# A change to a kernel

A Trainium2 kernel in raw Bass. Each change is traced through the code before it is run; then its result is given, and at the end why.

## The inputs

From the reference program:

~~~python
D_MODEL = 1024
BATCH = 1
SEQ = 256
DEPTH = 1
DEC_BATCH = 8
DEC_SEQ = 4
PAST_LEN = 2048
PAGE_SIZE = 128
HEAD_DIM = 64
ROPE_DIM = HEAD_DIM // 4
ROPE_THETA = 500000.0
SWA_Q_HEADS = 8
SWA_KV_HEADS = 2
SWA_WINDOW = 128
DIL_PAIRS = ((128, 1), (512, 4), (2048, 16))
DIL_KV_HEADS = 4
DIL_Q_HEADS = DIL_KV_HEADS * len(DIL_PAIRS)
DIL_MAX_WINDOW = 2048
MEM_TOKENS = 256
MEM_HEADS = 4
N_BRANCHES = 3
N_EXPERTS = 32
TOP_K = 4
D_FF = D_MODEL
SWIGLU_LIMIT = 7.0
SWIGLU_ALPHA = 1.702
BLOCK = 128
MOE_BLOCK = 128
RMS_EPS = 1e-5
IN_SPLITS = (SWA_Q_HEADS * HEAD_DIM, SWA_KV_HEADS * HEAD_DIM, SWA_KV_HEADS * HEAD_DIM,
             DIL_Q_HEADS * HEAD_DIM, DIL_KV_HEADS * HEAD_DIM, DIL_KV_HEADS * HEAD_DIM,
             MEM_HEADS * HEAD_DIM, N_BRANCHES * D_MODEL)
IN_WIDTH = sum(IN_SPLITS)
kernel_name = 'hybrid_swa_dilated_mem_moe_step'
_drawn_inputs = setup_inputs
def setup_inputs(seed: int = 0) -> dict:
    key = jax.random.key(seed)
    ks = jax.random.split(key, 26)
    f32 = jnp.float32
    def nrm(k, shape, scale):
        return jax.random.normal(k, shape, f32) * scale
    def gain(k, shape):
        return 1.0 + 0.05 * jax.random.normal(k, shape, f32)
    d = D_MODEL
    la = min(SWA_WINDOW, PAST_LEN)
    lb = min(DIL_MAX_WINDOW, PAST_LEN)
    kva = (DEPTH, DEC_BATCH, la, SWA_KV_HEADS, HEAD_DIM)
    kvb = (DEPTH, DEC_BATCH, lb, DIL_KV_HEADS, HEAD_DIM)
    kvm = (DEPTH, DEC_BATCH, MEM_TOKENS, MEM_HEADS, HEAD_DIM)
    wa = SWA_Q_HEADS * HEAD_DIM
    wb = DIL_KV_HEADS * HEAD_DIM
    wc = MEM_HEADS * HEAD_DIM
    return {
        'x_prompt': nrm(ks[0], (BATCH, SEQ, d), 1.0),
        'x_sample': nrm(ks[1], (DEC_BATCH, DEC_SEQ, d), 1.0),
        'cache_swa_k': nrm(ks[2], kva, 1.0),
        'cache_swa_v': nrm(ks[3], kva, 1.0),
        'cache_dil_k': nrm(ks[4], kvb, 1.0),
        'cache_dil_v': nrm(ks[5], kvb, 1.0),
        'cache_mem_k': nrm(ks[6], kvm, 1.0),
        'cache_mem_v': nrm(ks[7], kvm, 1.0),
        'mem_prompt': nrm(ks[8], (BATCH, MEM_TOKENS, d), 1.0),
        'norm_attn': gain(ks[9], (DEPTH, d)),
        'norm_mem': gain(ks[10], (DEPTH, d)),
        'w_in': nrm(ks[11], (DEPTH, d, IN_WIDTH), d ** -0.5),
        'w_mem_kv': nrm(ks[12], (DEPTH, d, 2 * wc), d ** -0.5),
        'sinks': nrm(ks[13], (DEPTH, SWA_Q_HEADS), 0.5),
        'w_br_a': nrm(ks[14], (DEPTH, wa, d), wa ** -0.5),
        'w_br_b': nrm(ks[15], (DEPTH, wb, d), wb ** -0.5),
        'w_br_c': nrm(ks[16], (DEPTH, wc, d), wc ** -0.5),
        'w_out': nrm(ks[17], (DEPTH, d, d), d ** -0.5),
        'norm_ffn': gain(ks[18], (DEPTH, d)),
        'w_router': nrm(ks[19], (DEPTH, d, N_EXPERTS), d ** -0.5),
        'b_router': nrm(ks[20], (DEPTH, N_EXPERTS), 0.01),
        'w_gate_up': nrm(ks[21], (DEPTH, N_EXPERTS, d, 2 * D_FF), d ** -0.5),
        'b_gate_up': nrm(ks[22], (DEPTH, N_EXPERTS, 2 * D_FF), 0.01),
        'w_down': nrm(ks[23], (DEPTH, N_EXPERTS, D_FF, d), D_FF ** -0.5),
        'b_down': nrm(ks[24], (DEPTH, N_EXPERTS, d), 0.01),
        'norm_final': gain(ks[25], (d,)),
    }
def setup_inputs(seed=0):
    import zlib
    import numpy as np
    out = dict(_drawn_inputs(seed))
    spreads = {}
    factors = {'sinks': 8.0, 'b_gate_up': 8.0, 'b_down': 8.0}
    for name, (base, spread) in spreads.items():
        noise = np.random.default_rng([zlib.crc32(name.encode()), seed]).standard_normal(out[name].shape)
        drawn = base * np.exp(spread * noise) if base else spread * noise
        out[name] = jnp.asarray(drawn.astype(out[name].dtype))
    for name, factor in factors.items():
        out[name] = (out[name] * factor).astype(out[name].dtype)
    return out
~~~

## The kernel

This version passes the check below. Parts that the changes do not touch are left out, as marked.

~~~python
from contextlib import ExitStack
import numpy as np
import concourse.bass as bass
from concourse import mybir
F32 = mybir.dt.float32
BF16 = mybir.dt.bfloat16
I32 = mybir.dt.int32
U32 = mybir.dt.uint32
ALU = mybir.AluOpType
ACT = mybir.ActivationFunctionType
AX = mybir.AxisListType
P = 128
D = 1024
KC = D // P
SEQ = 256
NB_S, NQ_S = 8, 4
NS = NB_S * NQ_S
# ... lines 18 to 22 left out
TT = SEQ + NS
WIN_A = 128
GROUPS = ((128, 1), (512, 4), (2048, 16))
NE = 32
TOPK = 4
BT = 64
NOV = (TT * TOPK) // BT
NBLK = NE + NOV
# ... lines 31 to 36 left out
LB, LA, LM = 2048, 128, 256
# ... lines 38 to 41 left out
def constants():
# ... lines 43 to 60 left out
    before = new_i <= i[:, None]
# ... lines 62 to 79 left out
    put("iota_slot", np.broadcast_to(np.arange(BT) + 1, (P, BT)))
    put("iota_e", np.broadcast_to(np.arange(NE), (P, NE)))
    put("e_base", np.broadcast_to(np.arange(NE) * BT + 1, (P, NE)))
    put("kmod", np.broadcast_to((p % NE)[:, None], (P, BT)))
# ... lines 84 to 91 left out
def lay_params(gain_rows, sinks, b_router, w_router):
    return np.ascontiguousarray(np.concatenate([
        gain_rows.reshape(3, KC, P).transpose(2, 0, 1).reshape(P, 3 * KC),
# ... lines 95 to 97 left out
        w_router.reshape(KC, P, NE).transpose(1, 0, 2).reshape(P, KC * NE),
        gain_rows[2].reshape(4, P, 2).transpose(1, 0, 2).reshape(P, KC)], 1), dtype=np.float32)
NPARAM = 3 * KC + 8 + 2 + NE + KC * NE + KC
CONST_AT = constants()[1]
NCONST = sum(n for _, n in CONST_AT.values())
def build(nc, d):
    es = ExitStack()
    with es:
        def sb(name, cols, dt=F32):
            return es.enter_context(nc.sbuf_tensor(name, [P, cols], dt))[:, :]
        def sem(name):
            return es.enter_context(nc.semaphore(name))
        SLOT = 2048
        ring = sb("ring", 12 * SLOT)
        cst = sb("cst", NCONST)
# ... lines 113 to 125 stand in the diff
        def const(name, n=P):
            a, w = CONST_AT[name]
            return cst[0:n, a:a + w]
        ident = const("ident")
        wblk = [ring[:, i * 2 * SLOT:(i + 1) * 2 * SLOT].rearrange("p (k n) -> p k n", n=512) for i in (0, 1)]
        aux = ring[:, 4 * SLOT:8 * SLOT]
# ... lines 132 to 140 left out
        gate_area = ring[:, 8 * SLOT:12 * SLOT]
        gT = gate_area[:, 0:24 * TT].rearrange("p (m t) -> p m t", t=TT)
        mem_tok = gate_area[:, 0:2 * D].rearrange("p (t n) -> p t n", n=D)
        memT = gate_area[:, 2 * D:4 * D].rearrange("p (k t) -> p k t", t=2 * P)
# ... lines 145 to 148 left out
        x_v = x_tok.rearrange("p (t n) -> p t n", n=D)
        h_v = h_tok.rearrange("p (t n) -> p t n", n=D)
        oT = h_tok[:, 0:8 * TT].rearrange("p (k t) -> p k t", t=TT)
        hT_v = hT.rearrange("p (k t) -> p k t", t=TT)
        kv = kv_tok.rearrange("p (t n) -> p t n", n=768)
        mkv = mkv_tok.rearrange("p (t n) -> p t n", n=512)
        qT_v = qT.rearrange("p (c t) -> p c t", t=TT)
        kT_v = kT.rearrange("p (c t) -> p c t", t=TT)
        mkT_v = mkT.rearrange("p (c t) -> p c t", t=LM)
        pT_s = probs[:, 0:11 * P].rearrange("p (c q) -> p c q", q=P)
        pT_n = probs[0:NS, 11 * P:14 * P].rearrange("p (c q) -> p c q", q=P)
        gain_v = params[:, 0:24].rearrange("p (g k) -> p g k", k=KC)
# ... lines 161 to 163 left out
        wrt_v = params[:, 34 + NE:34 + NE + KC * NE].rearrange("p (k e) -> p k e", e=NE)
        gain_pair = params[:, NPARAM - KC:NPARAM]
        bias_raw = [pT[:, 512 * i:512 * (i + 1)] for i in (0, 1)]
        bias_gu = mkv_tok[:, 0:1024].bitcast(BF16)
        b_dn = hT[0:NE, 0:D]
# ... lines 169 to 175 stand in the diff
        xTe = cring[:, 2240:2752].rearrange("p (q m) -> p q m", m=P)
        xg_sb = cring[:, 4040:4552]
        aTe = cring[:, 2752:3264].rearrange("p (q m) -> p q m", m=P)
        y2 = [cring[:, 3264:3776], pT[:, 384:896]]
# ... lines 180 to 189 left out
        out_dma copy_dma v_self zeros sumsq root rstd ssum_ready hn_v hn_done tr_done tr_evicted proj_done
        proj_evicted rope_done gate_done gate_evicted gates_ready
        scores_done stat_ready exp_done p_ready pt_done pt_evicted pv_done o_evicted
        qw_ready kt_done ktv_evicted kta_evicted s_scores_b s_scores_done s_stat s_exp s_p_ready s_pt_done s_pt_evicted s_ptv_evicted
        s_pv_done s_ob_ready s_tok_done s_toka_evicted s_tokb_evicted s_ot_done osel_ready ehot_ready bias_split kc2_in kc3_in s_o_evicted br_done merged wout_done x2_done xtr_done xtr_evicted rt_done rt_evicted rsum_done mask_ready rank_done
# ... lines 195 to 203 stand in the diff
        def wblk_ready(eng, i):
            eng.wait_ge(S[f"wblk{i % 2}_in"], 16 * sum(wblk_dmas[i % 2:i + 1:2]))
        def wait_wblk_used(eng, i):
            if i <= W_MEM:
                eng.wait_ge(S["proj_done"], min(3 * i + 3, 17))
            elif i in W_GATE:
# ... lines 210 to 217 left out
        def unit_shape(u):
            t, br, _ = units[u]
            nk = 2 * P if br == "c" or t == 1 else P
            return (3 if br == "b" else 4), nk
        def unit_probs(u):
            n, nk = unit_shape(u)
            return probs[:, (u % 2) * 1024:(u % 2) * 1024 + n * nk].rearrange("p (n k) -> p n k", k=nk)
# ... lines 225 to 227 left out
        def st(u, kind, n=4):
            return stat[:, 12 * u + 4 * kind:12 * u + 4 * kind + n]
        norm_st = stat[:, 180:204]
        s_st = stat[:, 204:256]
        def head_pair(src, t, pair):
            return src[0:NTOK[t], t, pair * P:(pair + 1) * P]
# ... lines 234 to 254 left out
        def tr_view(g):
            pieces, dst, _ = tr_groups[g]
# ... lines 257 to 273 left out
        SP = bank(0, 4)
        SC_B = SP[:, 0:NSM_B]
        SC_C = SP[:, NSM_B:NSM_B + LM]
        SC_A = SP[:, 1536:1536 + 2 * NSM_A].rearrange("p (v n) -> p v n", n=NSM_A)
        PR_B = s_probs[:, 0:NSM_B]
        PR_C = s_probs[:, NSM_B:NSM_B + LM]
        PR_A = s_probs[:, NSM_B + LM:NSM_B + LM + 2 * NSM_A].rearrange("p (v n) -> p v n", n=NSM_A)
        def sc_bank(n, t):
            if isinstance(n, int) and n < NPAIR:
                return (6, 4, 6)[t]
            return (0, 2, 6)[t]
        def selt_bank(n):
            return 6 if isinstance(n, int) and n == NPAIR else 4
# ... lines 287 to 315 left out
        r_tab = area(2170, NOV + NGRP).bitcast(I32)
        r_grp = area(2200, 4)
        r_top = area(2240, 3, 8)
        r_cut = area(2264, 3, NE)
# ... lines 320 to 325 stand in the diff
        GATES_FIRST = 4
        GATES_IN_VALUES = (1, 3, 5)
        def kt_bank(g):
            return bank(4 + g % 3)
        def gate_bank(m):
            return 6 if m in (1, 3, 18) else 7
        def evict_kt(eng, b, gi, copy, done):
# ... lines 333 to 336 left out
            copy(kTs2[b % 2][:, at:at + n], kt_bank(g)[:, 0:n]).then_inc(S[done], 1)
        @block.sync
        def _(sp):
# ... lines 340 to 346 left out
            def load_wblk(i):
                dst, s = wblk[i % 2], S[f"wblk{i % 2}_in"]
                if i >= 2:
                    wait_wblk_used(sp, i - 2)
                if i in W_QKV:
                    a, b = qkv_cols[i]
                    sp.dma_start(dst[:, :, 0:b - a], w_in[:, :, a:b]).then_inc(s, 16)
                elif i == W_MEM:
                    sp.dma_start(dst, d["w_mem_kv"][0].rearrange("(k p) n -> p k n", p=P)).then_inc(s, 16)
                elif i in W_GATE:
                    a = GATE0 + 512 * (i - 6)
                    sp.dma_start(dst, w_in[:, :, a:a + 512]).then_inc(s, 16)
                elif i in W_BR:
                    n = slice(512 * (i - 12), 512 * (i - 11))
                    a = d["w_br_a"][0].rearrange("(v j q) n -> v q j n", v=2, q=HD)
                    sp.dma_start(dst[0:64, 0:4, :], a[0][:, :, n]).then_inc(s, 16)
                    sp.dma_start(dst[64:128, 0:4, :], a[1][:, :, n]).then_inc(s, 16)
                    sp.dma_start(dst[:, 4:6, :], d["w_br_b"][0].rearrange("(m p) n -> p m n", p=P)[:, :, n]).then_inc(s, 16)
                    sp.dma_start(dst[:, 6:8, :], d["w_br_c"][0].rearrange("(m p) n -> p m n", p=P)[:, :, n]).then_inc(s, 16)
            copies = [(x, b) for x in ("k", "v") for b in range(NB_S)]
            def copy_cache():
                if copies:
                    x, b = copies.pop(0)
                    n = (LB - NQ_S) * 256
                    src = d[f"cache_dil_{x}"][0, b].rearrange("r h n -> (r h n)")[NQ_S * 256:]
                    dst = d[f"dil_{x}_s"][0, b].rearrange("r h n -> (r h n)")[0:n]
                    sp.dma_start(dst.rearrange("(a n) -> a n", a=64), src.rearrange("(a n) -> a n", a=64)) \
                        .then_inc(S["copy_dma"], 16)
            def load_cache(i):
                x, b = "kv"[i // NB_S], i % NB_S
                if i < NB_S:
                    s, sm = cslot[i % 2], S[f"kc{i % 2}_in"]
                    if i >= 2:
                        sp.wait_ge(S["kt_done"], 5 * (i - 1))
                else:
                    s, sm = vslot[b % 4], S[f"kc{b % 4}_in"]
                    if b < 2:
                        sp.wait_ge(S["kt_done"], 5 * (NB_S - 1 + b))
                    elif b == 2:
                        sp.wait_ge(S["s_scores_done"], 1)
                    elif b == 3:
# ... lines 388 to 398 left out
            def store_new_kv():
# ... lines 400 to 402 left out
                for x, (a, b) in (("k", (0, 128)), ("v", (384, 512))):
                    sp.dma_start(d[f"swa_{x}_p"][0, 0].rearrange("r h n -> r (h n)"), kv[:, 1, a:b]).then_inc(S["out_dma"], 16)
                    sp.dma_start(d[f"swa_{x}_s"][0].rearrange("b r h n -> b r (h n)")[:, LA - NQ_S:, :],
                                    kv[0:NS, 2, a:b]).then_inc(S["out_dma"], 16)
                    outs += 2
                for x, (a, b) in (("k", (128, 384)), ("v", (512, 768))):
                    sp.dma_start(d[f"dil_{x}_p"][0, 0].rearrange("(t p) h n -> p t (h n)", p=P), kv[:, 0:2, a:b]).then_inc(S["out_dma"], 16)
                    sp.dma_start(d[f"dil_{x}_s"][0].rearrange("b r h n -> b r (h n)")[:, LB - NQ_S:, :],
                                    kv[0:NS, 2, a:b]).then_inc(S["out_dma"], 16)
                    outs += 2
                for x, a in (("k", 0), ("v", 256)):
                    sp.dma_start(d[f"mem_{x}_p"][0, 0].rearrange("(t p) h n -> p t (h n)", p=P),
                                    mkv[:, :, a:a + 256]).then_inc(S["out_dma"], 16)
                    outs += 1
                assert 16 * outs == KV_OUT
            load_wblk(0)
            sp.dma_start(cst[:, P:], d["consts"][:, P:]).then_inc(S["cst_in"], 16)
            for i in range(1, 9):
                load_wblk(i)
                if i >= 2:
                    copy_cache()
            sp.wait_ge(S["tr_evicted"], TR_H + TR_Q)
# ... lines 425 to 435 stand in the diff
                dst = d[f"swa_{x}_s"][0].rearrange("b r h n -> b (r h n)")[:, 0:n]
                sp.dma_start(dst.rearrange("b (a n) -> b a n", a=16), src.rearrange("b (a n) -> b a n", a=16)) \
                    .then_inc(S["copy_dma"], 16)
            for i in range(2, 12):
                load_cache(i)
            load_wblk(12)
# ... lines 442 to 503 stand in the diff
                sp.dma_start(y_p[:, t, :], x_v[:, t, :]).then_inc(S["out_dma"], 16)
            sp.wait_ge(S["fin_done"], 3)
            for h in range(2):
                sp.dma_start(d["y_s"].rearrange("b i n -> (b i) n")[:, 512 * h:512 * h + 512], x_dec[NS * h:NS * h + NS, :]) \
                    .then_inc(S["out_dma"], 16)
            sp.wait_ge(S["out_dma"], KV_OUT + 64)
            sp.wait_ge(S["copy_dma"], 16 * (2 * NB_S + 2))
        @block.gpsimd
        def _(pool):
# ... lines 513 to 515 left out
            def load_bias(c):
                src = d["b_gate_up"][0][:, 512 * c:512 * c + 512]
                for part in range(3):
                    pool.dma_start(bias_raw[c % 2][NE * part:NE * part + NE, :], src).then_inc(S[f"bias{c % 2}_in"], 16)
            def split_bias(c):
                raw = bias_raw[c % 2]
                dst = bias_gu[:, 512 * c:512 * c + 512]
                done = 5 * c
                pool.wait_ge(S[f"bias{c % 2}_in"], 48 * (c // 2 + 1))
                pool.tensor_copy(dst[0:96, :], raw[0:96, :]).then_inc(S["bias_split"], 1)
                pool.wait_ge(S["bias_split"], done + 1)
                pool.tensor_tensor(raw[0:64, :], raw[0:64, :], dst[0:64, :], ALU.subtract).then_inc(S["bias_split"], 1)
                pool.wait_ge(S["bias_split"], done + 2)
                pool.tensor_copy(dst[0:64, :], raw[0:64, :]).then_inc(S["bias_split"], 1)
                pool.wait_ge(S["bias_split"], done + 3)
                pool.tensor_tensor(raw[0:32, :], raw[0:32, :], dst[0:32, :], ALU.subtract).then_inc(S["bias_split"], 1)
                pool.wait_ge(S["bias_split"], done + 4)
                pool.tensor_copy(dst[0:32, :], raw[0:32, :]).then_inc(S["bias_split"], 1)
                pool.wait_ge(S["bias_split"], done + 5)
            pool.wait_ge(S["pv_done"], NU)
            pool.wait_ge(S["out_dma"], KV_OUT)
# ... lines 537 to 545 left out
            pool.dma_start(g_final, d["norm_final"].unsqueeze(0).to_broadcast([P, D])).then_inc(S["gain_in"], 16)
            pool.wait_ge(S["x2_split"], 1)
            for h in range(2):
                pool.dma_start(g_final2[NS * h:NS * h + NS, :],
                               d["norm_final"].unsqueeze(0)[:, 512 * h:512 * h + 512].to_broadcast([NS, 512])) \
                    .then_inc(S["g2_in"], 16)
        @block.scalar
        def _(act_e):
            def sumsq_and_scale(src, dst, n_rows, col, junk):
# ... lines 555 to 562 left out
            for t in range(3):
                act_e.wait_ge(S[f"x{t}_in"], 16)
                sumsq_and_scale(x_v[0:NTOK[t], t, :], None, NTOK[t], t, h_v[0:NTOK[t], t, :])
                roots(t, t + 1, t + 1)
            def scale_rows(src, dst, rows, n):
                act_e.activation(dst, src, ACT.Copy, scale=norm_st[0:rows, 16 + n:17 + n]).then_inc(S["hn_done"], 1)
# ... lines 569 to 609 left out
            def evict_gate():
# ... lines 611 to 613 left out
                act_e.activation(gT[:, m, :], bank(gate_bank(m))[:, 0:TT], ACT.Copy).then_inc(S["gate_evicted"], 1)
# ... lines 615 to 636 left out
            def evict_pt(u):
# ... lines 638 to 640 left out
                src, dst = pt_view(u)
                act_e.activation(dst, src, ACT.Copy).then_inc(S["pt_evicted"], 1)
# ... lines 643 to 744 left out
            def evict_y(b, pair, odd):
                act_e.wait_ge(S["y_done"], b + 1)
                if odd == 0:
                    act_e.wait_ge(S["sc_done"], 3 * pair + 3)
# ... lines 749 to 751 left out
            def evict_selt(n):
                act_e.wait_ge(S["selt_done"], n + 1)
                if not isinstance(n, int) or n >= 1:
                    act_e.wait_ge(S["sc_done"], 3 * n)
                    act_e.activation(selT, bank(selt_bank(n))[:, 0:TT], ACT.Copy).then_inc(S["selt_evicted"], 1)
                else:
                    act_e.activation(gateT, bank(4)[0:NE, 0:TT], ACT.Copy).then_inc(S["selt_evicted"], 1)
# ... lines 759 to 762 left out
            act_e.activation(x_dec[NS:2 * NS, :], x_v[0:NS, 2, 512:1024], ACT.Copy).then_inc(S["x2_split"], 1)
            for b in range(1, NE):
# ... lines 765 to 773 left out
                if b == COUNT_AT:
                    act_e.wait_ge(S["tables"], 1)
                    n_pair = act_e.value_load(r_tab[0:1, NOV:NOV + 1], min_val=NPAIR, max_val=NBLK // 2)
# ... lines 777 to 779 left out
            with act_e.If(n_pair > NPAIR):
                with act_e.Fori(NPAIR, NBLK // 2, NGRP // 2) as g:
                    with act_e.If(g < n_pair):
                        for j in range(NGRP):
                            b, pair = 2 * g + j, g + j // 2
# ... lines 785 to 791 left out
            for t in range(3):
                act_e.wait_ge(S["sc_added"], 3 * n_pair + (t + 1))
# ... lines 794 to 796 left out
                else:
                    act_e.activation(h_v[0:64, 2, 0:512], x_dec, ACT.Square, accum_out=norm_st[0:64, 3:4]).then_inc(S["sumsq"], 1)
                    act_e.wait_ge(S["x2_sums"], 1)
                    roots(t, t + 1, 9 + t)
        @block.tensor
        def _(pe):
            def transposes(g):
                pieces, _, _ = tr_groups[g]
# ... lines 805 to 939 left out
            def k_transposes(b):
                pe.wait_ge(S[f"kc{b % 2}_in"], 96 * (b // 2 + 1))
                for gi in range(5):
# ... lines 943 to 945 left out
                    pieces, _ = kt_group(cslot[b % 2], gi)
# ... lines 947 to 950 left out
            for b in range(NB_S):
# ... lines 952 to 954 left out
                done = 5 * (b + 1)
                pe.wait_ge(S["ktv_evicted"], (done + 1) // 2)
                pe.wait_ge(S["kta_evicted"], done // 2)
# ... lines 958 to 1014 left out
            for b in range(NB_S):
                pe.wait_ge(S[f"kc{b % 4}_in"], 96 * (4 + b // 4 + 1) if b % 4 < 2 else 96 * (b // 4 + 1))
# ... lines 1017 to 1115 left out
            for n in range(2):
                pe.wait_ge(S[f"wo{n}_in"], 16)
# ... lines 1118 to 1167 left out
            def gather(b):
                pe.wait_ge(S["sel_ready"], b + 1)
                if not isinstance(b, int) or b >= 1:
                    pe.wait_ge(S["xg_evicted"], b)
                for t in range(3):
                    n = NTOK[t]
                    for h in range(2):
                        ins = pe.matmul(bank(6)[64 * h:64 * h + 64, :], sel[0:n, t, :],
                                        h_v[0:n, t, h * 512:(h + 1) * 512], start=(t == 0), stop=(t == 2),
                                        skip_group_check=True)
                ins.then_inc(S["gath_done"], 1)
            def x_transposes(b):
                pe.wait_ge(S["xg_evicted"], b + 1)
                if not isinstance(b, int) or b >= 1:
# ... lines 1182 to 1186 left out
            def sel_transposes(n):
                pe.wait_ge(S["selg_ready"], n + 1)
                if not isinstance(n, int) or n >= 1:
                    pe.wait_ge(S["sc_added"], 3 * n)
                for t in range(3):
                    r, tok = NTOK[t], slice(TOK0[t], TOK0[t] + NTOK[t])
                    if isinstance(n, int) and n == 0:
# ... lines 1194 to 1196 left out
                ins.then_inc(S["selt_done"], 1)
            def scatter(n, t):
                first = isinstance(n, int) and n == 0
                if t == 0:
                    pe.wait_ge(S["selt_evicted"], n + 1)
# ... lines 1202 to 1204 left out
                    else:
                        pe.wait_ge(S["y_evicted"], 4 * n - 1)
                        pe.wait_ge(S["sc_added"], 3 * n)
                elif t == 2 and sc_bank(n, 2) == sc_bank(n, 0):
                    pe.wait_ge(S["sc_added"], 3 * n + 1)
                r, tok = NTOK[t], slice(TOK0[t], TOK0[t] + NTOK[t])
                for h in range(2):
# ... lines 1212 to 1214 left out
                    ins = pe.matmul(out, gateT[:, tok] if first else selT[:, tok],
                                    b_dn[:, 512 * h:512 * h + 512] if first else y2[h], start=True, stop=True,
                                    skip_group_check=True)
                ins.then_inc(S["sc_done"], 1)
            def gate_up(b, gu0, one_hot):
                pe.wait_ge(S["xt_ready"], b + 1)
# ... lines 1221 to 1233 stand in the diff
                        if k == 0:
                            sel_transposes(b // 2)
                        elif k in (2, 4, 6):
                            scatter(b // 2, k // 2 - 1)
                for u in range(2):
                    for h in range(2):
                        ins = pe.matmul(bank(gu0 + u)[64 * h:64 * h + 64, :], one_hot,
                                        bias_gu[0:96, u * D + h * 512:u * D + (h + 1) * 512], start=False, stop=True,
                                        skip_group_check=True)
                ins.then_inc(S["gu_done"], 1)
            def a_transposes(b):
                pe.wait_ge(S["act_ready"], b + 1)
                if not isinstance(b, int) or b >= 1:
# ... lines 1247 to 1250 left out
                ins.then_inc(S["at_done"], 1)
            def down(b, j0, j1):
                if j0 == 0:
                    if not isinstance(b, int) or b >= 1:
# ... lines 1255 to 1268 stand in the diff
            x_transposes(0)
            pe.wait_ge(S["bias_split"], 20)
            pe.wait_ge(S["ehot_ready"], 1)
            gate_up(0, 0, expert_hot(0))
# ... lines 1273 to 1278 left out
            for b in range(1, NE):
                gate_up(b, 2 * (b % 2), expert_hot(b))
                if b % 2 == 1:
                    pe.wait_ge(S["sc_added"], 3 * (b // 2) + 2)
                a_transposes(b - 1)
                if b + 1 < NE:
                    if b % 2 == 1:
                        pe.wait_ge(S["sc_added"], 3 * (b // 2) + 3)
# ... lines 1287 to 1291 left out
                if b == COUNT_AT:
                    pe.wait_ge(S["tables"], 1)
                    n_pair = pe.value_load(r_tab[0:1, NOV:NOV + 1], min_val=NPAIR, max_val=NBLK // 2)
            a_transposes(NE - 1)
            down(NE - 1, 0, 2)
            sel_transposes(NPAIR)
            down(NE - 1, 2, 4)
            for t in range(3):
                scatter(NPAIR, t)
            with pe.If(n_pair > NPAIR):
                with pe.Fori(NPAIR, NBLK // 2, NGRP // 2) as g:
                    with pe.If(g < n_pair):
                        for j in range(NGRP):
                            b, pair = 2 * g + j, g + j // 2
                            pe.wait_ge(S["sc_added"], 3 * pair + 3)
# ... lines 1307 to 1312 left out
                            if j % 2 == 1:
                                sel_transposes(pair + 1)
                                for t in range(3):
                                    scatter(pair + 1, t)
        @block.vector
        def _(v):
# ... lines 1319 to 1328 left out
            def inverse_roots(a, b, n_root):
# ... lines 1330 to 1332 left out
                link(v.scalar_tensor_tensor(tmp, ss, D * EPS, inv, ALU.add, ALU.mult))
# ... lines 1334 to 1342 left out
            def evict_tr(g, seq):
                pieces, dst, gain = tr_groups[g]
# ... lines 1345 to 1557 left out
            v.tensor_tensor(sel[:, 0::2, :], const("iota_slot").unsqueeze(1).to_broadcast([P, 2, BT]),
                            r_loc[:, 0::2, 0:1].to_broadcast([P, 2, BT]), ALU.is_equal).then_inc(S["sel0_ready"], 1)
# ... lines 1560 to 1567 left out
            def select(b):
                if b >= 1:
                    v.wait_ge(S["gath_done"], b)
                v.tensor_tensor(sel, const("iota_slot").unsqueeze(1).to_broadcast([P, 3, BT]),
                                r_loc[:, :, b:b + 1].to_broadcast([P, 3, BT]), ALU.is_equal).then_inc(S["sel_ready"], 1)
# ... lines 1573 to 1612 left out
            v.tensor_tensor(r_gm, r_gap, r_sum.unsqueeze(2).to_broadcast([P, 3, NE]), ALU.mult).then_inc(S["selg_ready"], 1)
# ... lines 1614 to 1617 left out
            link(v.tensor_scalar(r_base, r_ovs, float(BT), float(BT * (NE - 1) + 1), ALU.mult, ALU.add))
            link(v.tensor_tensor(r_base, r_base, const("e_base"), ALU.subtract))
            link(v.tensor_scalar(r_rank, r_loc, 1.0, None, ALU.subtract))
            link(v.tensor_scalar(r_ge, r_rank, float(BT), None, ALU.is_ge))
# ... lines 1622 to 1630 left out
            link(v.memset(brow, float(NE * BT)))
# ... lines 1632 to 1643 left out
            link(v.tensor_scalar(r_grp[0:1, 3:4], r_grp[0:1, 3:4], float(NPAIR), None, ALU.add))
            signal(v.tensor_copy(r_tab[0:1, NOV:NOV + 1], r_grp[0:1, 3:4]), "tables")
            def gate_select(pair, odd, rank, gate):
                if odd == 0:
                    v.wait_ge(S["selt_done"], pair + 1)
                for t in range(3):
                    ins = v.scalar_tensor_tensor(selg[:, t, BT * odd:BT * odd + BT], const("iota_slot"), rank(t),
                                                 gate(t).to_broadcast([P, BT]), ALU.is_equal, ALU.mult)
                if odd == 1:
                    ins.then_inc(S["selg_ready"], 1)
            def gate_select_block(b):
                if b == 0:
                    v.wait_ge(S["selg_ready"], 1)
                gate_select(b // 2, b % 2, lambda t: r_loc[:, t, b:b + 1], lambda t: r_gm[:, t, b:b + 1])
            def add_rows(n):
                for t in range(3):
                    v.wait_ge(S["sc_done"], 3 * n + (t + 1))
                    if not isinstance(n, int) or n >= 1:
                        v.wait_ge(S["sc_added"], 3 * n - (2 - t))
                    elif t == 2:
                        v.wait_ge(S["x2_split"], 1)
                    xs, rows = (x_v[:, t, :], bank(sc_bank(n, t), 2)) if t < 2 else (x_dec, bank(sc_bank(n, t))[0:64, :])
                    v.tensor_tensor(xs, xs, rows, ALU.add).then_inc(S["sc_added"], 1)
            for b in range(1, NE):
                activate(b - 1, 2 * ((b - 1) % 2), link)
                if b % 2 == 1:
                    add_rows(b // 2)
                gate_select_block(b - 1)
                if b + 1 < NE:
                    select(b + 1)
                    evict_x(b + 1)
                if b == COUNT_AT:
# ... lines 1676 to 1682 stand in the diff
            def v_overflow(b, pair, odd):
                seen = [0]
                def own(ins):
                    seen[0] += 1
                    ins.then_inc(S["v_self"], 1)
# ... lines 1688 to 1690 left out
                own(v.scalar_tensor_tensor(sel_d, sel_d, float(BT), sel_d, ALU.is_le, ALU.mult))
                own(v.tensor_reduce(vt, sel_d.rearrange("p (t e) -> p t e", e=NE), AX.X, ALU.add))
                v.tensor_tensor(sel, const("iota_slot").unsqueeze(1).to_broadcast([P, 3, BT]),
                                vt.unsqueeze(2).to_broadcast([P, 3, BT]), ALU.is_equal).then_inc(S["sel_ready"], 1)
# ... lines 1695 to 1697 left out
                gate_select(pair, odd, lambda t: vt[:, t:t + 1], lambda t: vg[:, t:t + 1])
                own(v.tensor_scalar(brow, brow, float(BT), None, ALU.add))
# ... lines 1700 to 1704 left out
                v.wait_ge(S["y_done"], b)
                v.tensor_scalar(sel_b[:, :], const("kmod", 96), ecur[0:96, :], None, ALU.is_equal) \
                    .then_inc(S["selb_ready"], 1)
                evict_x(b)
                activate(b, 0, own)
                if odd == 1:
# ... lines 1711 to 1720 stand in the diff
                ins.then_inc(S["tail_self"], 1)
                v.wait_ge(S["tail_self"], tail[0])
            v.wait_ge(S["gain_in"], 16)
            v.wait_ge(S["g2_in"], 32)
            for t in range(3):
                ss, tmp, inv = norm_st[:, t:t + 1], norm_st[:, 8 + t:9 + t], norm_st[:, 16 + t:17 + t]
                if t == 1:
# ... lines 1728 to 1731 left out
                    v.tensor_tensor(norm_st[0:64, 2:3], part, swap, ALU.add).then_inc(S["x2_sums"], 1)
                v.wait_ge(S["root"], 8 + t)
                tail_link(v.reciprocal(inv, tmp))
                tail_link(v.scalar_tensor_tensor(tmp, ss, D * EPS, inv, ALU.add, ALU.mult))
                tail_link(v.tensor_tensor(tmp, tmp, inv, ALU.mult))
                tail_link(v.tensor_scalar(tmp, tmp, -0.5 * D ** 0.5, 1.5 * D ** 0.5, ALU.mult, ALU.add))
                tail_link(v.tensor_tensor(inv, inv, tmp, ALU.mult))
                xs, gs = (x_v[:, t, :], g_final) if t < 2 else (x_dec, g_final2)
                v.scalar_tensor_tensor(xs, xs, inv[0:xs.shape[0], :], gs, ALU.mult, ALU.mult).then_inc(S["fin_done"], 1)
_INS = ['x_prompt', 'x_sample', 'cache_swa_k', 'cache_swa_v', 'cache_dil_k', 'cache_dil_v', 'cache_mem_k',
        'cache_mem_v', 'mem_prompt', 'w_in', 'w_mem_kv', 'w_br_a', 'w_br_b', 'w_br_c', 'w_out',
        'w_gate_up', 'b_gate_up', 'w_down', 'b_down', 'norm_final']
_OUTS = [('y_p', (1, SEQ, D)), ('y_s', (NB_S, NQ_S, D)),
         ('swa_k_p', (1, 1, LA, 2, HD)), ('swa_v_p', (1, 1, LA, 2, HD)),
         ('dil_k_p', (1, 1, SEQ, 4, HD)), ('dil_v_p', (1, 1, SEQ, 4, HD)),
         ('mem_k_p', (1, 1, LM, 4, HD)), ('mem_v_p', (1, 1, LM, 4, HD)),
         ('swa_k_s', (1, NB_S, LA, 2, HD)), ('swa_v_s', (1, NB_S, LA, 2, HD)),
         ('dil_k_s', (1, NB_S, LB, 4, HD)), ('dil_v_s', (1, NB_S, LB, 4, HD))]
def kernel(**inputs):
# ... lines 1751 to 1754 left out
    for name in _INS:
        a = np.ascontiguousarray(inputs[name])
        arrays["in_" + name] = a
        d[name] = nc.dram_tensor("in_" + name, a.shape, mybir.dt.from_np(a.dtype), kind="ExternalInput").ap()
    packed = lay_params(np.stack([inputs[n].reshape(D) for n in ("norm_attn", "norm_mem", "norm_ffn")]),
                        inputs["sinks"], inputs["b_router"], inputs["w_router"])
    arrays["in_params"] = packed
    d["params"] = nc.dram_tensor("in_params", packed.shape, F32, kind="ExternalInput").ap()
    table, _ = constants()
    arrays["in_consts"] = table
    d["consts"] = nc.dram_tensor("in_consts", table.shape, F32, kind="ExternalInput").ap()
    for name, shape in _OUTS:
        d[name] = nc.dram_tensor("out_" + name, shape, F32, kind="ExternalOutput").ap()
    build(nc, d)
    r = run_bass_kernel_spmd(nc, [arrays], core_ids=[0])
    return tuple(r.results[0]["out_" + name] for name, _ in _OUTS)
~~~

## The check

Each version is built for the chip and then run in the instruction-level simulator with its race detector on. The run must end, and the outputs must be finite and agree with the reference within bounds. A version can fail by a data race, a semaphore race, a deadlock, NaN or inf, wrong values, a read of memory that it has not written, or a refusal by the build. The simulator fills memory that was never written with NaN and refuses most reads of bytes that still belong to an earlier tile.

## Change 1, to the kernel above

~~~diff
--- before.py
+++ after.py
@@ -113,13 +113,14 @@
         x_tok = sb("x_tok", 3 * D)
         h_tok = sb("h_tok", 3 * D)
         hT = sb("hT", KC * TT)
-        kv_tok = sb("kv_tok", 3 * 768)
+        late = sb("late", 3 * 768 + 3 * TT + 2 * LM + 2 * 1024)
+        kv_tok = late[:, 0:2304]
         mkv_tok = sb("mkv_tok", 2 * 512)
         cring = sb("cring", 2 * 2432)
         qT = sb("qT", 12 * TT)
-        kT = sb("kT", 3 * TT)
-        mkT = sb("mkT", 2 * LM)
-        probs = sb("probs", 2 * 1024)
+        kT = late[:, 2304:2304 + 3 * TT]
+        mkT = late[:, 3168:3168 + 2 * LM]
+        probs = late[:, 3680:3680 + 2048]
         pT = sb("pT", 2 * 512)
         stat = sb("stat", 256)
         params = sb("params", NPARAM)
@@ -169,7 +170,7 @@
         gateT = hT[0:NE, D:D + TT]
         selT = cring[:, 4552:4552 + TT]
         selg = pT[:, 0:3 * P].rearrange("p (t s) -> p t s", t=3)
-        e_hot = probs[0:96, 0:1024].bitcast(BF16).rearrange("p (e s) -> p e s", s=BT)
+        e_hot = probs[0:96, 1024:2048].bitcast(BF16).rearrange("p (e s) -> p e s", s=BT)
         rt = qT
         sel = cring[:, 0:192].rearrange("p (t s) -> p t s", s=BT)
         g_min, g_sig, u_clip, act = [cring[:, 192 + 512 * n:704 + 512 * n] for n in range(4)]
@@ -195,9 +196,10 @@
         sel0_ready cnt_done nov_ready ov_done ov_evicted gaps_ready gap_exp tables bdn_in bias0_in bias1_in wo0_in wo1_in
         sel_ready gath_done xg_evicted xt_done xt_ready gu_done g_ready sig_ready act_ready at_done at_evicted
         y_done y_evicted gu_used d_used selb_ready
-        gain_in selg_ready selt_done selt_evicted sc_done sc_added fin_done x2_split g2_in x2_sums""".split()
+        gain_in selg_ready selt_done selt_evicted sc_done sc_added fin_done x2_split g2_in x2_sums last_in""".split()
         S = {n: sem(n) for n in names}
-        pair_in = [sem(f"pair{k}_in") for k in range(6)]
+        NSLOT = 7
+        pair_in = [sem(f"pair{k}_in") for k in range(NSLOT)]
         block = es.enter_context(nc.Block())
         W_QKV, W_MEM, W_GATE, W_BR = range(5), 5, range(6, 12), (12, 13)
         wblk_dmas = [4 if i in W_BR else 1 for i in range(14)]
@@ -320,6 +322,20 @@
         lT = area(2432, 384)
         r_cnt = area(2214, 4)
         g_final = area(2400, D)
+        pair_buf = [late[:, 0:2 * SLOT]] + [ring[:, 2 * SLOT * i:2 * SLOT * (i + 1)] for i in (0, 1, 4, 5, 2, 3)]
+        stream = [("g", 0, k) for k in range(4)]
+        for e in range(1, NE):
+            stream += [("g", e, k) for k in range(4)] + [("d", e - 1, j) for j in range(2)]
+        stream += [("d", NE - 1, j) for j in range(2)]
+        place = {piece: i for i, piece in enumerate(stream)}
+        LAST = stream[-1]
+        def pair_at(kind, b, k):
+            if isinstance(b, int):
+                i = place[(kind, b, k)]
+                return i % NSLOT, 16 * (i // NSLOT + 1)
+            i = k if kind == "g" else 4 + k
+            fixed = len(range(i, len(stream), NSLOT))
+            return i, 16 * (b + (fixed - NE + 1))
         KV_OUT = 16 * 10
         NPAIR = NE // 2
         COUNT_AT = 8
@@ -425,11 +441,14 @@
             load_cache(0)
             load_cache(1)
             store_new_kv()
+            copy_cache()
+            copy_cache()
             for i in (9, 10):
                 load_wblk(i)
                 copy_cache()
                 copy_cache()
             load_wblk(11)
+            copy_cache()
             for x in "kv":
                 n = (LA - NQ_S) * 128
                 src = d[f"cache_swa_{x}"][0].rearrange("b r h n -> b (r h n)")[:, NQ_S * 128:]
@@ -442,62 +461,66 @@
             for i in range(12, 16):
                 load_cache(i)
             load_wblk(13)
-            def load_pair(k, e):
-                if k < 4:
+            def load_pair(i):
+                kind, e, k = stream[i]
+                dst, done = pair_buf[i % NSLOT], pair_in[i % NSLOT]
+                if kind == "g":
                     src = d["w_gate_up"][0, e, 256 * k:256 * (k + 1), :].rearrange("(p c) n -> p (c n)", c=2)
                 else:
-                    src = d["w_down"][0, e, 512 * (k - 4):512 * (k - 3), :].rearrange("(p c) n -> p (c n)", c=4)
-                return sp.dma_start(ring[:, 2 * k * SLOT:2 * (k + 1) * SLOT], src).then_inc(pair_in[k], 16)
+                    src = d["w_down"][0, e, 512 * k:512 * (k + 1), :].rearrange("(p c) n -> p (c n)", c=4)
+                if stream[i] == LAST:
+                    sp.dma_start(dst[:, 0:SLOT], src[:, 0:SLOT]).then_inc(done, 16)
+                    sp.dma_start(dst[:, SLOT:2 * SLOT], src[:, SLOT:2 * SLOT]).then_inc(S["last_in"], 16)
+                else:
+                    sp.dma_start(dst, src).then_inc(done, 16)
+            def wait_pair_used(i):
+                kind, e, k = stream[i]
+                if kind == "g":
+                    sp.wait_ge(S["gu_used"], 8 * e + 2 * k + 2)
+                elif k == 0:
+                    sp.wait_ge(S["d_used"], 3 * e + 2)
+                else:
+                    sp.wait_ge(S["y_done"], e + 1)
             sp.wait_ge(S["s_o_evicted"], 1)
+            sp.wait_ge(S["out_dma"], KV_OUT)
             for n in range(2):
                 sp.dma_start(wo[n], w_out[:, :, 512 * n:512 * (n + 1)]).then_inc(S[f"wo{n}_in"], 16)
+            load_pair(0)
             while copies:
                 copy_cache()
             for i in W_BR:
                 wait_wblk_used(sp, i)
-                load_pair(i - 12, 0)
+                load_pair(i - 11)
             sp.wait_ge(S["merged"], 8)
-            load_pair(4, 0)
-            load_pair(5, 0)
+            load_pair(3)
+            load_pair(4)
             for n in range(2):
                 sp.wait_ge(S["wout_done"], 5 + n)
-                load_pair(2 + n, 0)
-            def load_dyn(k, e):
-                if k < 4:
+                load_pair(5 + n)
+            def load_dyn(kind, k, b, e):
+                if kind == "g":
                     src = d["w_gate_up"][0][bass.ds(e, 1), 256 * k:256 * (k + 1), :].rearrange("o (p c) n -> (o p) (c n)", c=2)
                 else:
-                    src = d["w_down"][0][bass.ds(e, 1), 512 * (k - 4):512 * (k - 3), :] \
-                        .rearrange("o (p c) n -> (o p) (c n)", c=4)
-                return sp.dma_start(ring[:, 2 * k * SLOT:2 * (k + 1) * SLOT], src).then_inc(pair_in[k], 16)
-            def load_gate_up(b):
-                for k in range(4):
-                    sp.wait_ge(S["gu_used"], 8 * (b - 1) + 2 * k + 2)
-                    load_pair(k, b)
-            def load_down(b):
-                sp.wait_ge(S["d_used"], 3 * (b - 1) + 2)
-                load_pair(4, b)
-                sp.wait_ge(S["y_done"], b)
-                load_pair(5, b)
-            load_gate_up(1)
-            for b in range(2, NE):
-                load_gate_up(b)
-                load_down(b - 1)
-                if b == COUNT_AT:
+                    src = d["w_down"][0][bass.ds(e, 1), 512 * k:512 * (k + 1), :].rearrange("o (p c) n -> (o p) (c n)", c=4)
+                i, _ = pair_at(kind, b, k)
+                return sp.dma_start(pair_buf[i], src).then_inc(pair_in[i], 16)
+            for i in range(NSLOT, len(stream)):
+                wait_pair_used(i - NSLOT)
+                load_pair(i)
+                if stream[i] == ("g", COUNT_AT, 3):
                     sp.wait_ge(S["tables"], 1)
                     n_pair = sp.value_load(r_tab[0:1, NOV:NOV + 1], min_val=NPAIR, max_val=NBLK // 2)
-            load_down(NE - 1)
             with sp.If(n_pair > NPAIR):
                 with sp.Fori(NPAIR, NBLK // 2, NGRP // 2) as g:
                     with sp.If(g < n_pair):
                         for j in range(NGRP):
                             b = 2 * g + j
                             e = sp.value_load(r_tab[0:1, bass.ds(b - NE, 1)], min_val=0, max_val=NE - 1)
-                            sp.wait_ge(S["gu_used"], 8 * b)
+                            sp.wait_ge(S["y_done"], b)
                             for k in range(4):
-                                load_dyn(k, e)
-                            sp.wait_ge(S["y_done"], b)
-                            for k in range(4, 6):
-                                load_dyn(k, e)
+                                load_dyn("g", k, b, e)
+                            for k in range(2):
+                                load_dyn("d", k, b, e)
             y_p = d["y_p"][0].rearrange("(t p) n -> p t n", p=P)
             for t in range(2):
                 sp.wait_ge(S["fin_done"], t + 1)
@@ -1221,13 +1244,14 @@
                 if not isinstance(b, int) or b >= 2:
                     pe.wait_ge(S["act_ready"], b - 1)
                 for k in range(KC):
+                    slot, landed = pair_at("g", b, k // 2)
                     if k % 2 == 0:
-                        pe.wait_ge(pair_in[k // 2], 16 * b + 16)
+                        pe.wait_ge(pair_in[slot], landed)
                     for u in range(2):
                         for h in range(2):
-                            a = k * SLOT + u * D + h * 512
+                            a = (k % 2) * SLOT + u * D + h * 512
                             ins = pe.matmul(bank(gu0 + u)[64 * h:64 * h + 64, :],
-                                            xTe[:, k % 4, (k // 4) * 64:(k // 4) * 64 + 64], ring[:, a:a + 512],
+                                            xTe[:, k % 4, (k // 4) * 64:(k // 4) * 64 + 64], pair_buf[slot][:, a:a + 512],
                                             start=(k == 0), stop=False, skip_group_check=True)
                     ins.then_inc(S["gu_used"], 1)
                     if isinstance(b, int) and b % 2 == 1:
@@ -1255,14 +1279,18 @@
                         pe.wait_ge(S["y_evicted"], 2 * b)
                     pe.wait_ge(S["at_evicted"], b + 1)
                 for j in range(j0, j1):
+                    slot, landed = pair_at("d", b, j // 2)
                     if j % 2 == 0:
-                        pe.wait_ge(pair_in[4 + j // 2], 16 * b + 16)
+                        pe.wait_ge(pair_in[slot], landed)
+                    elif isinstance(b, int) and ("d", b, j // 2) == LAST:
+                        pe.wait_ge(S["last_in"], 16)
                     for kk in (2 * j, 2 * j + 1):
                         for h in range(2):
-                            a = (8 + j) * SLOT + (kk % 2) * D + h * 512
+                            a = (j % 2) * SLOT + (kk % 2) * D + h * 512
                             ins = pe.matmul(bank(5)[64 * h:64 * h + 64, :],
                                             aTe[:, kk % 4, (kk // 4) * 64:(kk // 4) * 64 + 64],
-                                            ring[:, a:a + 512], start=(kk == 0), stop=(kk == KC - 1), skip_group_check=True)
+                                            pair_buf[slot][:, a:a + 512], start=(kk == 0), stop=(kk == KC - 1),
+                                            skip_group_check=True)
                     ins.then_inc(S["d_used" if j < 3 else "y_done"], 1)
             def expert_hot(b):
                 return e_hot[:, b, :]
@@ -1676,7 +1704,6 @@
                     n_pair = v.value_load(r_tab[0:1, NOV:NOV + 1], min_val=NPAIR, max_val=NBLK // 2)
             activate(NE - 1, 2 * ((NE - 1) % 2), link)
             gate_select_block(NE - 1)
-            add_rows(NPAIR)
             base = chain[0]
             per_block = 4 + 5 + 2 + 2
             vg = bsel[1][:, 0:3]
@@ -1711,10 +1738,13 @@
                     add_rows(pair + 1)
                 assert seen[0] == per_block, seen
             with v.If(n_pair > NPAIR):
+                add_rows(NPAIR)
                 with v.Fori(NPAIR, NBLK // 2, NGRP // 2) as g:
                     with v.If(g < n_pair):
                         for j in range(NGRP):
                             v_overflow(2 * g + j, g + j // 2, j % 2)
+            with v.If(n_pair < NPAIR + 1):
+                add_rows(NPAIR)
             tail = [0]
             def tail_link(ins):
                 tail[0] += 1
~~~

### Trace

1. The diff, hunk by hunk.
- `late` replaces `kv_tok`, `kT`, `mkT` and `probs` as separate tensors.
- `e_hot` moves from `probs` columns 0:1024 to 1024:2048.
- Semaphore `last_in` is added, and `pair_in` goes from 6 to 7.
- `pair_buf`, `stream`, `place` and `pair_at` are new.
- `copy_cache` gains three earlier calls.
- The SP weight loads become one in-order stream over 7 slots, and the overflow loads wait on `y_done`.
- `gate_up` and `down` read `pair_buf[slot]`.
- `add_rows(NPAIR)` moves into two `v.If` arms.

2. Space and views. TT = 288, so `late` has 2304 + 864 + 512 + 2048 = 5728 columns, the sum of the four old tensors. Views: `kv_tok` 0:2304, `kT` 2304:3168, `mkT` 3168:3680, `probs` 3680:5728. They are disjoint, and SBUF does not grow.

3. Does slot 0 overlap something live during the expert phase? `pair_buf[0]` is `late[:, 0:4096]`: all of `kv_tok`, `kT`, `mkT` and `probs` columns 0:416. The new `e_hot` is `late` 4704:5728, so the slot does not touch it. The old position, 3680:4704, would have collided. Printed expert views such as `bias_gu` (`mkv_tok`), `b_dn` and `gateT` (`hT`), `selg` (`pT`), `sel`, `xTe`, `aTe` (`cring`) and `rt` (`qT`) lie elsewhere. Where `x_dec` and `g_final2` live is left out.

4. Is `e_hot` at its new place written while the old contents are still read? `pT_s` is `probs` 0:1408 and `pT_n` 1408:1792. The old `e_hot` already overlapped `pT_s` chunks 0 to 7, so its writer already had to follow the sample value matmuls; the new place overlaps chunks 8 to 10 and `pT_n`, operands of the same phase. The writer's own wait is left out, so only the printed part speaks: nothing shows a hazard. The reader's line `pe.wait_ge(S["ehot_ready"], 1)` stands.

5. Is the first write of slot 0 ordered? `load_pair(0)` follows `sp.wait_ge(S["s_o_evicted"], 1)` and `sp.wait_ge(S["out_dma"], KV_OUT)`. The stores from `kv` are among the ten counted by `KV_OUT` = 160, and later `out_dma` increments come only from the final stores, so 160 means all ten landed. `s_o_evicted` comes after the sample outputs, which follow the score and value matmuls reading `kT`, `mkT`, `kv` and `probs`; the Trainium skill states that matmuls start and complete in program order. Both kinds of reader are covered as far as the printed lines go.

6. Are the other first loads ordered? Slots 1 and 2 are ring pieces 0 and 1 (`wblk`), after `wait_wblk_used(sp, 12)` and `(sp, 13)`. Slots 3 and 4 are pieces 4 and 5 (the gate area), after `merged` 8. Slots 5 and 6 are pieces 2 and 3 (`aux`), after `wout_done` 5 and 6. Each region keeps the guard that the removed `load_pair` calls had.

7. Stream counts. Length is 4 + 31·6 + 2 = 192. The order g0, g1, d0, g2, d1, … , g31, d30, d31 is PE's order: `gate_up(b)` then `down(b - 1)`. First trip i = 7: ("g",1,3) into slot 0 waits on piece 0, `gu_used` 2, and PE increments once per k, so k = 0 and 1 are done. PE waits for 16·2 = 32. Middle, i = 100: (100 − 4) = 96 = 16·6, so it is ("g",17,0), slot 2, value 16·15 = 240; it waits on i = 93, (93 − 4) = 14·6 + 5, i.e. ("d",14,1), hence `y_done` 15, set after `down(14)`. Last, i = 191: ("d",31,1), slot 2, value 448; it waits on i = 184, ("g",31,0), `gu_used` 250 = 8·31 + 2. For ("d",e,0) the wait is `d_used` 3e + 2; PE adds three per block, so j = 0 and 1 are done. All agree.

8. Can two DMAs on one `pair_in` fill each other's count? The Trainium skill warns that two transfers in flight on one semaphore can do that. Piece i + 7 is issued only after PE consumed piece i, and PE had waited for its full count. One transfer per slot is in flight. LAST is split: the first half raises slot 2, the second raises `last_in`, so they use separate semaphores.

9. LAST's reads. Piece columns are c·D. Block 31 j = 2 (kk 4, 5) reads 0:2048 after 448; j = 3 (kk 6, 7) reads 2048:4096 after `pe.wait_ge(S["last_in"], 16)`. Halves match. For gate pieces, (k % 2)·SLOT within the slot equals the former k·SLOT within its pair.

10. Does the stream deadlock? Piece i needs only piece i − 7 consumed, and PE consumes in the same order, so PE never needs a piece behind the one SP is blocked on. SP stops for `tables` after ("g",8,3), before d7. Vector signals `tables` before its `for b in range(1, NE)` loop, so it needs no later weights. This closes.

11. Overflow blocks. `fixed` is 28 for slots 0 to 2 and 27 for slots 3 to 5. At b = 32 the wait is 16·29 or 16·28, one load beyond the fixed ones; each later block adds one per slot. SP waits `y_done` ≥ b before reusing slots; at b = 32 that follows all of `down(31)`, and so every earlier matmul. The dropped `gu_used` wait is implied by this. Slot 6 is unused.

12. `add_rows(NPAIR)`. `n_pair` is an integer, so `n_pair > NPAIR` and `n_pair < NPAIR + 1` are complementary and exactly one copy runs. Either copy makes three `sc_added` increments, 49 to 51, at the same point in Vector's order: after `gate_select_block(NE - 1)` and before any overflow block. It uses no `link` or `own`, so `base` and `per_block` stay valid. PE's `sc_added` 3·pair + 3 = 51 at pair 16 is met inside the taken arm before Vector needs PE's overflow work.

13. `copy_cache`: 7 + 2 + 4 + 1 = 14, and the `while` issues the last two; total 16, so the final `copy_dma` wait still matches 2·8 + 2. These are DRAM copies with the same ranges.

14. Weighing. The riskiest new access is the DMA of weights into `late[:, 0:4096]`; the `s_o_evicted` and `out_dma` waits close it, and moving `e_hot` clears the later conflict. The residual risk is a left-out view inside `kv_tok`, `kT`, `mkT` or low `probs`. No fault follows from the printed lines; the forecast is that the version passes.

Verdict before the run: it passes the check (chance of passing: 83 in 100).

### Result

The version passed the check. It also gave the right result on a Trainium2 chip.

## Why change 1 passed

A near version failed with a semaphore race:

~~~text
SemaphoreRace: PE (I-6381) waits for semaphore $214 pair2_in >= 448, which can be met by SP (I-626) (incremented it to 448) and also by SP (I-627) (incremented it to 464): on hardware the wait may pass after either.
~~~

From that version to this one:

~~~diff
--- before.py
+++ after.py
@@ -197,5 +197,5 @@
         sel_ready gath_done xg_evicted xt_done xt_ready gu_done g_ready sig_ready act_ready at_done at_evicted
         y_done y_evicted gu_used d_used selb_ready
-        gain_in selg_ready selt_done selt_evicted sc_done sc_added fin_done x2_split g2_in x2_sums""".split()
+        gain_in selg_ready selt_done selt_evicted sc_done sc_added fin_done x2_split g2_in x2_sums last_in""".split()
         S = {n: sem(n) for n in names}
         NSLOT = 7
@@ -335,5 +335,5 @@
                 return i % NSLOT, 16 * (i // NSLOT + 1)
             i = k if kind == "g" else 4 + k
-            fixed = len(range(i, len(stream), NSLOT)) + (1 if i == place[LAST] % NSLOT else 0)
+            fixed = len(range(i, len(stream), NSLOT))
             return i, 16 * (b + (fixed - NE + 1))
         KV_OUT = 16 * 10
@@ -471,5 +471,5 @@
                 if stream[i] == LAST:
                     sp.dma_start(dst[:, 0:SLOT], src[:, 0:SLOT]).then_inc(done, 16)
-                    sp.dma_start(dst[:, SLOT:2 * SLOT], src[:, SLOT:2 * SLOT]).then_inc(done, 16)
+                    sp.dma_start(dst[:, SLOT:2 * SLOT], src[:, SLOT:2 * SLOT]).then_inc(S["last_in"], 16)
                 else:
                     sp.dma_start(dst, src).then_inc(done, 16)
@@ -1284,5 +1284,5 @@
                         pe.wait_ge(pair_in[slot], landed)
                     elif isinstance(b, int) and ("d", b, j // 2) == LAST:
-                        pe.wait_ge(pair_in[slot], landed + 16)
+                        pe.wait_ge(S["last_in"], 16)
                     for kk in (2 * j, 2 * j + 1):
                         for h in range(2):
~~~

The easiest place to break is the last weight piece, ("d", 31, 1), which is split into two DMAs so that `down` can start on its first half. It is piece 191, slot 2, and PE waits for `pair2_in` at 16·28 = 448.

In the near version both halves raised `done`, taking `pair2_in` to 448 and 464 with no wait between the issues. The message says that PE's wait for 448 could be met by SP I-626 or SP I-627. Per the Trainium skill, a DMA's engines finish independently, so two in-flight transfers can fill one count together: 448 does not prove that the first half landed.

Here the second half does `.then_inc(S["last_in"], 16)`, and PE waits `pe.wait_ge(S["last_in"], 16)` before j = 3. Consequently `fixed` loses its extra 1 for slot 2, whose first overflow wait is 16·29 = 464.

Elsewhere in `stream` each slot has one load in flight, because `wait_pair_used(i - NSLOT)` follows PE's consumption of the previous piece; the overflow loads wait on `y_done` instead. The rule comes from the message and the skill page. The near version on a chip: not run.

The trace in hindsight. The forecast was right. Step 8 decided it: it saw one transfer per slot and the split last piece on two semaphores, exactly what the near version lacked. Steps 7, 9 and 11 recount correctly: 192 pieces, 448 for piece 191, halves 0:2048 and 2048:4096, and 28 or 27 fixed loads. Steps 3, 4 and 5 rested partly on left-out lines: the place of `x_dec` and `g_final2`, the wait of the `e_hot` writer, and the producer of `s_o_evicted`. The pass shows no fault there under the checker, and the chip run gave the right result.

To carry over. When a load is split into two DMAs so that its consumer can start on the first half, check that the halves raise different semaphores, or that the second half's increment is ordered after the first half's or after the wait that does not count it, and that every later expected count on the slot's semaphore matches.
